# MoE routing on the vector engine: expert counts and ranks held in SBUF before the token gather

A Trainium2 kernel in raw Bass, reviewed for correctness before it was run.

## The reference

~~~python
import jax
import jax.numpy as jnp
from jax import lax
import numpy as np
D_MODEL = 1024
BATCH = 1
SEQ = 256
DEPTH = 2
HEAD_DIM = 64
HEADS_PER_MIXER = 4
N_MIXERS = 4
N_HEADS = N_MIXERS * HEADS_PER_MIXER
MIX_WIDTH = N_HEADS * HEAD_DIM
QKV_WIDTH = 3 * HEADS_PER_MIXER * HEAD_DIM
Q_BLOCK = 128
IDX_HEADS = 8
IDX_DIM = 64
DSA_TOPK = 256
DILATED_PAIRS = ((128, 1), (512, 4), (2048, 16))
MOBA_BLOCK = 256
MOBA_TOPK = 3
N_ALIBI_MIXERS = 3
N_ALIBI_HEADS = N_ALIBI_MIXERS * HEADS_PER_MIXER
ALIBI_MAX_EXP = 8.0
N_IN = N_MIXERS * QKV_WIDTH + IDX_HEADS * IDX_DIM + IDX_DIM + IDX_HEADS
D_FF = 2816
N_EXPERTS = 8
TOP_K_EXPERTS = 2
D_FF_EXPERT = 3584
EXPERT_BLOCK = 128
NORM_EPS = 1e-6
ADA_INIT_SCALE = 0.5
kernel_name = "hybrid_sb_dsa_dilated_moba_moe_block"
def _rmsnorm(x, g):
    xf = x.astype(jnp.float32)
    y = xf * lax.rsqrt(jnp.mean(xf * xf, axis=-1, keepdims=True) + NORM_EPS)
    return (y * g.astype(jnp.float32)).astype(x.dtype)
def _alibi_slopes(mixer_pos):
    idx = jnp.arange(HEADS_PER_MIXER, dtype=jnp.float32) * N_ALIBI_MIXERS + (mixer_pos + 1)
    return jnp.exp2(-ALIBI_MAX_EXP * idx / N_ALIBI_HEADS)
def _split_heads(p):
    b, l, _ = p.shape
    p = p.reshape(b, l, 3, HEADS_PER_MIXER, HEAD_DIM)
    return p[:, :, 0].transpose(0, 2, 1, 3), p[:, :, 1].transpose(0, 2, 1, 3), p[:, :, 2].transpose(0, 2, 1, 3)
def _qblock(a, i, axis):
    return lax.dynamic_slice_in_dim(a, i * Q_BLOCK, Q_BLOCK, axis=axis)
def _merge_blocks(out):
    nq, b, h, q, d = out.shape
    return out.transpose(1, 2, 0, 3, 4).reshape(b, h, nq * q, d)
def _stick_breaking_attention(q, k, v):
    b, h, l, dh = q.shape
    scale = dh ** -0.5
    kpos = jnp.arange(l)
    def block(i):
        qs = _qblock(q, i, 2)
        qpos = i * Q_BLOCK + jnp.arange(Q_BLOCK)
        z = jnp.einsum('bhqd,bhkd->bhqk', qs, k).astype(jnp.float32) * scale
        past = kpos[None, :] < qpos[:, None]
        log_1m = jnp.where(past, jax.nn.log_sigmoid(-z), 0.0)
        after = lax.cumsum(log_1m, axis=3, reverse=True) - log_1m
        a = jnp.where(past, jnp.exp(jax.nn.log_sigmoid(z) + after), 0.0)
        return jnp.einsum('bhqk,bhkd->bhqd', a.astype(v.dtype), v)
    return _merge_blocks(lax.map(block, jnp.arange(l // Q_BLOCK)))
def _dsa_attention(q, k, v, q_idx, k_idx, w_idx, slopes):
    b, h, l, dh = q.shape
    n_sel = min(DSA_TOPK, l // 4)
    scale = dh ** -0.5
    kpos = jnp.arange(l)
    def block(i):
        qs = _qblock(q, i, 2)
        qi = _qblock(q_idx, i, 1)
        wi = _qblock(w_idx, i, 1).astype(jnp.float32) * IDX_HEADS ** -0.5
        qpos = i * Q_BLOCK + jnp.arange(Q_BLOCK)
        rel = jax.nn.relu(jnp.einsum('bqhd,bkd->bqhk', qi, k_idx).astype(jnp.float32) * IDX_DIM ** -0.5)
        score = jnp.einsum('bqh,bqhk->bqk', wi, rel)
        score = jnp.where(kpos[None, None, :] <= qpos[None, :, None], score, -jnp.inf)
        sel_score, sel_idx = lax.top_k(score, n_sel)
        kg = jax.vmap(lambda kk, ii: kk[:, ii])(k, sel_idx)
        vg = jax.vmap(lambda vv, ii: vv[:, ii])(v, sel_idx)
        dist = (qpos[None, :, None] - sel_idx).astype(jnp.float32)
        s = jnp.einsum('bhqd,bhqsd->bhqs', qs, kg).astype(jnp.float32) * scale
        s = s - slopes[None, :, None, None] * dist[:, None]
        s = jnp.where(jnp.isfinite(sel_score)[:, None], s, -jnp.inf)
        p = jax.nn.softmax(s, axis=-1)
        return jnp.einsum('bhqs,bhqsd->bhqd', p.astype(v.dtype), vg)
    return _merge_blocks(lax.map(block, jnp.arange(l // Q_BLOCK)))
def _dilated_attention(q, k, v, slopes):
    b, h, l, dh = q.shape
    scale = dh ** -0.5
    def block(i):
        qs = _qblock(q, i, 2)
        qpos = i * Q_BLOCK + jnp.arange(Q_BLOCK)
        outs, lses = [], []
        for window, dilation in DILATED_PAIRS:
            dist = jnp.arange(window // dilation + 1) * dilation
            kpos = qpos[:, None] - dist[None, :]
            kidx = jnp.maximum(kpos, 0)
            kg = k[:, :, kidx]
            vg = v[:, :, kidx]
            s = jnp.einsum('bhqd,bhqnd->bhqn', qs, kg).astype(jnp.float32) * scale
            s = s - slopes[:, None, None] * dist.astype(jnp.float32)
            s = jnp.where(kpos >= 0, s, -jnp.inf)
            m = jnp.max(s, axis=-1, keepdims=True)
            e = jnp.exp(s - m)
            den = jnp.sum(e, axis=-1, keepdims=True)
            outs.append(jnp.einsum('bhqn,bhqnd->bhqd', e, vg.astype(jnp.float32)) / den)
            lses.append(m + jnp.log(den))
        wts = jax.nn.softmax(jnp.stack(lses), axis=0)
        return jnp.sum(wts * jnp.stack(outs), axis=0).astype(v.dtype)
    return _merge_blocks(lax.map(block, jnp.arange(l // Q_BLOCK)))
def _moba_attention(q, k, v, slopes):
    b, h, l, dh = q.shape
    scale = dh ** -0.5
    nb = -(-l // MOBA_BLOCK)
    pad = nb * MOBA_BLOCK - l
    kb = jnp.pad(k, ((0, 0), (0, 0), (0, pad), (0, 0))).reshape(b, h, nb, MOBA_BLOCK, dh)
    vb = jnp.pad(v, ((0, 0), (0, 0), (0, pad), (0, 0))).reshape(b, h, nb, MOBA_BLOCK, dh)
    blk_len = jnp.clip(l - jnp.arange(nb) * MOBA_BLOCK, 1, MOBA_BLOCK).astype(jnp.float32)
    k_mean = kb.astype(jnp.float32).sum(axis=3) / blk_len[:, None]
    n_slots = min(MOBA_TOPK, nb - 1)
    offs = jnp.arange(MOBA_BLOCK)
    gather = jax.vmap(jax.vmap(lambda t, ii: t[ii]))
    def block(i):
        qs = _qblock(q, i, 2)
        qpos = i * Q_BLOCK + jnp.arange(Q_BLOCK)
        own = (i * Q_BLOCK) // MOBA_BLOCK
        k_own = lax.dynamic_index_in_dim(kb, own, axis=2, keepdims=False)
        v_own = lax.dynamic_index_in_dim(vb, own, axis=2, keepdims=False)
        own_pos = own * MOBA_BLOCK + offs
        s_own = jnp.einsum('bhqd,bhxd->bhqx', qs, k_own).astype(jnp.float32) * scale
        s_own = s_own - slopes[:, None, None] * (qpos[:, None] - own_pos[None, :]).astype(jnp.float32)
        s_own = jnp.where(own_pos[None, :] <= qpos[:, None], s_own, -jnp.inf)
        scores = [s_own]
        sel = []
        if n_slots > 0:
            g = jnp.einsum('bhqd,bhnd->bhqn', qs.astype(jnp.float32), k_mean)
            g = jnp.where(jnp.arange(nb) < own, g, -jnp.inf)
            g_val, g_idx = lax.top_k(g, n_slots)
            for j in range(n_slots):
                bj = g_idx[..., j]
                sel.append(bj)
                kg = gather(kb, bj)
                pos = bj[..., None] * MOBA_BLOCK + offs
                s = jnp.einsum('bhqd,bhqxd->bhqx', qs, kg).astype(jnp.float32) * scale
                s = s - slopes[:, None, None] * (qpos[:, None] - pos).astype(jnp.float32)
                s = jnp.where(jnp.isfinite(g_val[..., j:j + 1]), s, -jnp.inf)
                scores.append(s)
        p = jax.nn.softmax(jnp.concatenate(scores, axis=-1), axis=-1).astype(v.dtype)
        out = jnp.einsum('bhqx,bhxd->bhqd', p[..., :MOBA_BLOCK], v_own)
        for j, bj in enumerate(sel):
            vg = gather(vb, bj)
            out = out + jnp.einsum('bhqx,bhqxd->bhqd', p[..., (j + 1) * MOBA_BLOCK:(j + 2) * MOBA_BLOCK], vg)
        return out
    return _merge_blocks(lax.map(block, jnp.arange(l // Q_BLOCK)))
def _token_mixer(h, w_in, g_heads, w_out):
    b, l, _ = h.shape
    p = h @ w_in
    cuts = [int(c) for c in np.cumsum([QKV_WIDTH] * N_MIXERS + [IDX_HEADS * IDX_DIM, IDX_DIM])]
    pa, pb, pc, pd, pqi, pki, pwi = jnp.split(p, cuts, axis=-1)
    o_a = _stick_breaking_attention(*_split_heads(pa))
    o_b = _dsa_attention(*_split_heads(pb), pqi.reshape(b, l, IDX_HEADS, IDX_DIM), pki, pwi, _alibi_slopes(0))
    o_c = _dilated_attention(*_split_heads(pc), _alibi_slopes(1))
    o_d = _moba_attention(*_split_heads(pd), _alibi_slopes(2))
    o = jnp.concatenate([o_a, o_b, o_c, o_d], axis=1)
    o = _rmsnorm(o, g_heads[None, :, None, :])
    o = o.transpose(0, 2, 1, 3).reshape(b, l, MIX_WIDTH)
    return o @ w_out
def _swiglu(h, wg, wu, wd):
    return (jax.nn.silu(h @ wg) * (h @ wu)) @ wd
def _moe_ffn(h, w_router, w_gate, w_up, w_down):
    t, d = h.shape
    logits = h.astype(jnp.float32) @ w_router.astype(jnp.float32)
    top_val, top_idx = lax.top_k(logits, TOP_K_EXPERTS)
    gate = jax.nn.softmax(top_val, axis=-1)
    n_assign = t * TOP_K_EXPERTS
    flat_e = top_idx.reshape(-1).astype(jnp.int32)
    flat_tok = jnp.arange(n_assign, dtype=jnp.int32) // TOP_K_EXPERTS
    flat_g = gate.reshape(-1)
    order = jnp.argsort(flat_e)
    e_s, tok_s, g_s = flat_e[order], flat_tok[order], flat_g[order]
    counts = jnp.bincount(flat_e, length=N_EXPERTS).astype(jnp.int32)
    padded = (counts + EXPERT_BLOCK - 1) // EXPERT_BLOCK * EXPERT_BLOCK
    pad_end = jnp.cumsum(padded)
    pad_start = pad_end - padded
    start = jnp.cumsum(counts) - counts
    dest = pad_start[e_s] + jnp.arange(n_assign, dtype=jnp.int32) - start[e_s]
    n_slots = -(-n_assign // EXPERT_BLOCK) * EXPERT_BLOCK + N_EXPERTS * EXPERT_BLOCK
    n_blocks = n_slots // EXPERT_BLOCK
    slot_tok = jnp.zeros((n_slots,), jnp.int32).at[dest].set(tok_s)
    block_e = jnp.minimum(jnp.searchsorted(pad_end, jnp.arange(n_blocks, dtype=jnp.int32) * EXPERT_BLOCK, side='right'), N_EXPERTS - 1)
    xs = h[slot_tok].reshape(n_blocks, EXPERT_BLOCK, d)
    def expert_block(args):
        xb, e = args
        return _swiglu(xb, w_gate[e], w_up[e], w_down[e])
    ys = lax.map(expert_block, (xs, block_e)).reshape(n_slots, d)
    y_assign = ys[dest] * g_s[:, None].astype(h.dtype)
    return jnp.zeros_like(h).at[tok_s].add(y_assign)
def setup_inputs(seed: int = 0) -> dict:
    key = jax.random.key(seed)
    ks = jax.random.split(key, 17)
    n_dense = (DEPTH + 1) // 2
    n_moe = DEPTH // 2
    f32 = jnp.float32
    def nrm(k, shape, fan_in):
        return jax.random.normal(k, shape, f32) * fan_in ** -0.5
    def gain(k, shape):
        return 1.0 + 0.02 * jax.random.normal(k, shape, f32)
    return {
        'x': jax.random.normal(ks[0], (BATCH, SEQ, D_MODEL), f32),
        'c': jax.random.normal(ks[1], (BATCH, D_MODEL), f32),
        'w_ada': nrm(ks[2], (DEPTH, D_MODEL, 6 * D_MODEL), D_MODEL) * ADA_INIT_SCALE,
        'b_ada': 0.02 * jax.random.normal(ks[3], (DEPTH, 6 * D_MODEL), f32),
        'g_mix': gain(ks[4], (DEPTH, D_MODEL)),
        'w_in': nrm(ks[5], (DEPTH, D_MODEL, N_IN), D_MODEL),
        'g_heads': gain(ks[6], (DEPTH, N_HEADS, HEAD_DIM)),
        'w_out': nrm(ks[7], (DEPTH, MIX_WIDTH, D_MODEL), MIX_WIDTH),
        'g_ffn': gain(ks[8], (DEPTH, D_MODEL)),
        'w_ff_gate': nrm(ks[9], (n_dense, D_MODEL, D_FF), D_MODEL),
        'w_ff_up': nrm(ks[10], (n_dense, D_MODEL, D_FF), D_MODEL),
        'w_ff_down': nrm(ks[11], (n_dense, D_FF, D_MODEL), D_FF),
        'w_router': nrm(ks[12], (n_moe, D_MODEL, N_EXPERTS), D_MODEL),
        'w_exp_gate': nrm(ks[13], (n_moe, N_EXPERTS, D_MODEL, D_FF_EXPERT), D_MODEL),
        'w_exp_up': nrm(ks[14], (n_moe, N_EXPERTS, D_MODEL, D_FF_EXPERT), D_MODEL),
        'w_exp_down': nrm(ks[15], (n_moe, N_EXPERTS, D_FF_EXPERT, D_MODEL), D_FF_EXPERT),
        'g_final': gain(ks[16], (D_MODEL,)),
    }
def reference(x, c, w_ada, b_ada, g_mix, w_in, g_heads, w_out, g_ffn, w_ff_gate, w_ff_up, w_ff_down, w_router, w_exp_gate, w_exp_up, w_exp_down, g_final):
    b, l, d = x.shape
    cond = jax.nn.silu(c)
    for layer in range(DEPTH):
        mod = (cond @ w_ada[layer] + b_ada[layer])[:, None, :]
        shift_m, scale_m, gate_m, shift_f, scale_f, gate_f = jnp.split(mod, 6, axis=-1)
        hm = _rmsnorm(x, g_mix[layer]) * (1 + scale_m) + shift_m
        x = x + gate_m * _token_mixer(hm, w_in[layer], g_heads[layer], w_out[layer])
        hf = _rmsnorm(x, g_ffn[layer]) * (1 + scale_f) + shift_f
        i = layer // 2
        if layer % 2 == 0:
            y = _swiglu(hf, w_ff_gate[i], w_ff_up[i], w_ff_down[i])
        else:
            y = _moe_ffn(hf.reshape(b * l, d), w_router[i], w_exp_gate[i], w_exp_up[i], w_exp_down[i]).reshape(b, l, d)
        x = x + gate_f * y
    return _rmsnorm(x, g_final)
_drawn_inputs = setup_inputs
def setup_inputs(seed=0):
    import zlib
    import numpy as np
    out = dict(_drawn_inputs(seed))
    spreads = {}
    factors = {'g_heads': 3.708, 'g_ffn': 3.318, 'g_final': 2.875}
    for name, (base, spread) in spreads.items():
        noise = np.random.default_rng([zlib.crc32(name.encode()), seed]).standard_normal(out[name].shape)
        drawn = base * np.exp(spread * noise) if base else spread * noise
        out[name] = jnp.asarray(drawn.astype(out[name].dtype))
    for name, factor in factors.items():
        out[name] = (out[name] * factor).astype(out[name].dtype)
    return out
~~~

## The kernel before

This version failed with a data race:

~~~text
PsumBankConflict: PSUM bank conflict (core 0): PE WRITE(bank1) and the earlier DVE READ(bank1) both use PSUM bank 1, partitions 0-31, and nothing orders them: the earlier instruction is DVE instruction #630 and engine PE is only synchronized with DVE instructions through #628. Two engines may not access one 2048-byte PSUM bank within the same 32-partition quadrant at the same time, reads included and whether or not their bytes overlap (here partitions 0-127 on DVE and 0-127 on PE): the bank is one single-ported RAM per partition and the hardware does not arbitrate. On trn2 the NEFF runs to completion and NRT reports TRAINIUM_NC_ERROR_TYPE_PSUM_COLLISION (NRT_EXEC_COMPLETED_WITH_ERR, code 1004), a colliding read can return corrupted data and a colliding Activation or DVE write is mostly dropped; measured for every pairing of a PE write, an Activation read or write and a DVE read or write in one block, clean across quadrants and across banks. Order the two with a semaphore wait, or put them on different banks. (neuron-cc's scheduler fences such pairs, in a pass concourse does not run; Tile serializes the accesses to each PSUM bank.)
[cut]
~~~

Parts that the change does not touch are left out, as marked.

~~~python
from contextlib import ExitStack
import numpy as np
import concourse.bass as bass
from concourse import mybir
F32 = mybir.dt.float32
I32 = mybir.dt.int32
U32 = mybir.dt.uint32
ALU = mybir.AluOpType
ACT = mybir.ActivationFunctionType
AX_X = mybir.AxisListType.X
P = 128
T = 256
D = 1024
KC = D // P
DEPTH = 2
HD = 64
NH = 4
MIX = 4
QKV = 3 * NH * HD
IH = 8
DSA_K = T // 4
FF = 2816
NE = 8
FE = 3584
EPS = 1e-6
CW = 512
HC = CW // 2
SLOTS = 7
FJ = -(-FF // CW)
ES = 4
EW = FE // ES
EH = EW // 2
ET = EW // P
KP = KC // 2
BIG = 1e30
ARENA = 8800
TAKEN = -3e38
SQ = P + T
ALIBI = 12
C_IDENT, C_ONES, C_TRIU, C_NEGTRI, C_NEGONES, C_SLOT = (i * P for i in range(6))
C_FIRST = 2 * P
C_STICK = C_SLOT + T
C_CAUSAL = C_STICK + SQ
C_IOTA = C_CAUSAL + SQ
C_END = C_IOTA + NE
ADA = 6 * D // CW
GATES = (4, 5, 10, 11)
STICK, SPARSE, DILATED, LOCAL = range(MIX)
SEQ = (STICK, DILATED, LOCAL, SPARSE)
SLOPE_NO = {SPARSE: 0, DILATED: 1, LOCAL: 2}
TOPK_STEPS = DSA_K // 8
# ... lines 52 to 155 left out
PLANS = [plan(l) for l in range(DEPTH)]
STREAM = stream()
BASE = len(STREAM)
SHIFT = -BASE % SLOTS
PLACE = {key: ((i + SHIFT) % SLOTS, (i + SHIFT) // SLOTS) for i, key in enumerate(STREAM)}
FIRST_USE = {s: min(u for a, u in PLACE.values() if a == s) for s in range(SLOTS)}
ADA_SPLIT = 6
def ada_after(l, at):
    i = STREAM.index(at) + 1
    out = []
    while i < len(STREAM) and STREAM[i][0] == "ada":
        out.append(STREAM[i])
        i += 1
    return out
ADA_ORDER = [k for k in STREAM if k[0] == "ada"]
ADA_NO = {k: n for n, k in enumerate(ADA_ORDER)}
CAPS = (64, 96, 160)
UNITS = {1: [("half", 0)], 2: [("half", 0), ("quarter", 64)], 3: [("wide", 0), ("quarter", 128)],
         4: [("wide", 0), ("wide", 128)]}
ITEMS = {n: sum(2 if kind == "wide" else 1 for kind, _ in units) for n, units in UNITS.items()}
def constants():
    p = np.arange(P)[:, None]
    j = np.arange(P)[None, :]
    ct = np.zeros((P, C_END), np.float32)
    ct[:, C_IDENT:C_IDENT + P] = p == j
    ct[:, C_TRIU:C_TRIU + P] = p <= j
    ct[:, C_NEGTRI:C_NEGTRI + P] = -(p >= j).astype(np.float32)
    ct[:, C_NEGONES:C_NEGONES + P] = -1
    ct[:, C_ONES:C_ONES + P] = 1
    ct[:, C_SLOT:C_SLOT + T] = np.arange(1, T + 1)
    q = np.arange(T)[None, :]
    ct[:, C_STICK:C_STICK + T] = np.where(p < q, 0, -BIG)
    ct[:, C_STICK + T:C_STICK + SQ] = np.where(p < j, 0, -BIG)
    dist = np.concatenate([p - j, p + P - q], axis=1)
    ct[:, C_CAUSAL:C_CAUSAL + SQ] = np.where(dist >= 0, 0, -BIG)
    ct[:, C_IOTA:C_IOTA + NE] = np.arange(NE)
    windows = sum(((dist >= 0) & (dist % s == 0) & (dist <= w)).astype(np.float64)
                  for w, s in ((128, 1), (512, 4), (2048, 16)))
    bt = np.zeros((P, ALIBI, SQ), np.float32)
    for s, mixer in enumerate(SEQ[1:]):
        for h in range(NH):
            slope = 2.0 ** (-8.0 * (h * 3 + SLOPE_NO[mixer] + 1) / ALIBI)
            seen = windows if mixer == DILATED else (dist >= 0).astype(np.float64)
            bt[:, s * NH + h] = np.where(seen > 0, slope * dist - np.log(np.maximum(seen, 1)), BIG)
    return ct, bt
def build(nc, x, c, w_ada, b_ada, g_mix, w_in, g_heads, w_out, g_ffn, w_ff_gate, w_ff_up, w_ff_down,
          w_router, w_exp_gate, w_exp_up, w_exp_down, g_final, ctab_in, btab_in, out):
    with ExitStack() as ctx:
        def sb(name, shape, dt=F32):
            return ctx.enter_context(nc.sbuf_tensor(name, shape, dt))
        def sem(name):
            return ctx.enter_context(nc.semaphore(name))
        ring = sb("ring", [P, SLOTS, KC * CW])
        ct = sb("ct", [P, C_END])
        bt = sb("bt", [P, ALIBI, SQ])
        xs = sb("xs", [P, 2, D])
        xn = sb("xn", [P, 2, D])
        hT = sb("hT", [P, KC, T])
        gates = sb("gates", [P, 2, D])
        acc = sb("acc", [P, CW])
        rows = sb("rows", [P, P])
        rows2 = sb("rows2", [24, P])
        cols = sb("cols", [P, 152])
        cond = sb("cond", [P, KC])
        mcol = sb("mcol", [P, DEPTH, 48])
        acol = sb("acol", [P, DEPTH, 2, KC])
        st = sb("st", [P, 64])
        epst = sb("epst", [P, 2])
        arena = sb("arena", [P, ARENA])
        class At:
            at = 0
        def part(n):
            At.at += n
            assert At.at <= ARENA
            return arena[:, At.at - n:At.at]
        qkT = part(2 * 4 * T).rearrange("p (b t n) -> p b t n", b=2, t=4)
        iq = part(4 * T).rearrange("p (t n) -> p t n", t=4)
        vAB = part(2 * 2 * T).rearrange("p (m b n) -> p m b n", m=2, b=2)
        vCD = iq.rearrange("p (m b) n -> p m b n", m=2)
        ik = part(T)
        sc = part(2 * SQ).rearrange("p (b n) -> p b n", b=2)
        selm = part(SQ)
        zb = part(NH * SQ).rearrange("p (h n) -> p h n", h=NH)
        eb = part(NH * SQ).rearrange("p (h n) -> p h n", h=NH)
        relu = zb[:, 0:2]
        neg = eb[:, 0:2]
        ex = eb[:, 2:4]
        pt = zb[:, 0:2]
        sq = zb[:, 2:4].rearrange("p h n -> p (h n)")[:, 0:2 * T].rearrange("p (b n) -> p b n", b=2)
        iw = part(16).rearrange("p (b h) -> p b h", b=2)
        v8 = part(8)
        mn = part(24).rearrange("p (b h) -> p b h", b=2)
        den = part(24).rearrange("p (b h) -> p b h", b=2)
        rden = part(24).rearrange("p (b h) -> p b h", b=2)
        At.at = 0
        ffT = part(2 * 4 * T).rearrange("p (b t n) -> p b t n", b=2, t=4)
        fsg = part(2 * T).rearrange("p (b n) -> p b n", b=2)
        At.at = 0
        ys = part(2 * D).rearrange("p (q n) -> p q n", q=2)
        yacc = part(2 * D).rearrange("p (b n) -> p b n", b=2)
        sel = part(2 * 2 * T).rearrange("p (b n) -> p b n", b=2)
        selg = part(2 * T).rearrange("p (b n) -> p b n", b=2)
        selgT = part(2 * T).rearrange("p (q n) -> p q n", q=2)
        lg = part(2 * NE).rearrange("p (b e) -> p b e", b=2)
        top = part(2 * NE).rearrange("p (b e) -> p b e", b=2)
        topi = sb("topi", [P, 2, 8], U32)
        topf = part(2 * NE).rearrange("p (b e) -> p b e", b=2)
        oh = part(4 * NE).rearrange("p (b k e) -> p b k e", b=2, k=2)
        at = part(4 * NE).rearrange("p (b k e) -> p b k e", b=2, k=2)
        chosen = part(2 * NE).rearrange("p (b e) -> p b e", b=2)
        gt = part(8).rearrange("p (b e) -> p b e", b=2)
        pos = part(2 * (NE + 1)).rearrange("p (b r) -> p b r", b=2)
        gate = part(2 * (NE + 1)).rearrange("p (b r) -> p b r", b=2)
        total = part(NE)
        first = part(4 * 12).rearrange("p (a r) -> p a r", a=4)
        place = part(2 * 2 * 2).rearrange("p (h b k) -> p h b k", h=2, b=2)
        route = part(2 * (NE + 1)).rearrange("p (a r) -> p a r", a=2)
        wr = arena[:, ARENA - KC * NE:].rearrange("p (c e) -> p c e", c=KC)
        route_i = sb("route_i", [P, 2, NE + 1], I32)
        flat = ring.rearrange("p s n -> p (s n)")
        eg = flat[:, 0:KC * EW].rearrange("p (c n) -> p c n", c=KC)
        eu = flat[:, KC * EW:2 * KC * EW].rearrange("p (c n) -> p c n", c=KC)
        ed = flat[:, 2 * KC * EW:2 * KC * EW + ET * D].rearrange("p (c n) -> p c n", c=ET)
        TAIL = 2 * KC * EW + ET * D
        xall = flat[:, TAIL:TAIL + KC * 3 * T].rearrange("p (c n) -> p c n", c=KC)
        xsT = hT
        moe = bt.rearrange("p a n -> p (a n)")[:, D:]
        sg = moe[:, 0:2 * EH].rearrange("p (b n) -> p b n", b=2)
        hs = moe[:, 2 * EH:4 * EH].rearrange("p (b n) -> p b n", b=2)
        hsT = moe[:, 4 * EH:4 * EH + 2 * EW].rearrange("p (b n) -> p b n", b=2)
        def class_of(eng, r):
            return eng.value_load(route_i[0:1, 1, bass.ds(r, 1)], min_val=1, max_val=4)
        gfin = bt[:, 0:3, :].rearrange("p a n -> p (a n)")[:, 0:D]
        bank = [ctx.enter_context(nc.psum_tensor(f"bank{i}", [P, CW], F32)) for i in range(8)]
        full = [sem(f"full{i}") for i in range(SLOTS)]
        s_const, s_const2 = sem("const_in"), sem("late_const_in")
        s_tab, s_x, s_rows = sem("tables_in"), sem("x_in"), sem("rows_in")
        s_wr, s_gfin, s_out = sem("router_in"), sem("gfinal_in"), sem("out_done")
        setup_t, setup_c = sem("setup_transposed"), sem("setup_copied")
        cond_r = sem("cond_ready")
        acc_r, ada_p, ada_c = sem("ada_sums"), sem("ada_product"), sem("ada_copied")
        ss_r, sq_r, xn_r = sem("square_sums"), sem("root"), sem("xn_ready")
        tr_p, tr_v, tr_a = sem("transposed"), sem("transposed_copied_v"), sem("transposed_copied_a")
        proj_p, proj_c = sem("projected"), sem("projected_copied")
        is_p, is_a, is_v = sem("index_scores"), sem("index_relu"), sem("index_sum")
        z_p, z_v, sp_r = sem("stick_scores"), sem("stick_scores_copied"), sem("stick_softplus")
        ze_a = sem("stick_exp_ln")
        suf_p, stT_v, stA_a = sem("stick_suffix"), sem("stick_log_weights"), sem("stick_weights")
        s_p, n_v, e_a = sem("scores"), sem("biased_scores"), sem("exponentials")
        pt_p, pt_c = sem("weights_transposed"), sem("weights_copied")
        o_p, o_v = sem("mixer_output"), sem("mixer_output_copied")
        hr_v, hq_a, on_v = sem("head_square_sums"), sem("head_roots"), sem("heads_normed")
        wo_p, x_v = sem("mixed"), sem("x_updated")
        gu_p, sg_a, h_v, y_p = sem("gate_up"), sem("silu"), sem("hidden"), sem("ffn_out")
        r_p, r_v, r_a, route_v = sem("router_product"), sem("router_step"), sem("router_exp"), sem("routed")
        sel_v, gat_p, xall_a, xsT_v = sem("one_hots"), sem("gathered"), sem("gathered_a"), sem("expert_tokens")
        full_g = [sem(f"gate_in{i}") for i in range(KP)]
        full_u = [sem(f"up_in{i}") for i in range(KP)]
        full_d = [sem(f"down_in{i}") for i in range(3)]
        g_used, u_used, d_used = sem("gate_pieces_used"), sem("up_pieces_used"), sem("down_pieces_used")
        eg_p, eu_p, esg_a, eh_v = sem("expert_gate"), sem("expert_up"), sem("expert_silu"), sem("expert_hidden")
        et_p, et_a, ey_p = sem("expert_hidden_t"), sem("expert_hidden_t_copied"), sem("expert_out")
        selg_v, sgt_p, sgt_v = sem("scatter_weights"), sem("scatter_transposed"), sem("scatter_matrix")
        ys_a, ys_v, sct_p = sem("expert_out_copied_a"), sem("expert_out_copied_v"), sem("scattered")
        yzero_v, yacc_v = sem("banks_cleared"), sem("y_summed")
        dv, fin_a, fin_v = sem("vector_chain"), sem("final_act"), sem("final_ready")
        ident = ct[:, C_IDENT:C_IDENT + P]
        ones = ct[:, C_ONES:C_ONES + P]
        def slot(key, n):
            return ring[:, PLACE[key][0], 0:KC * n].rearrange("p (c n) -> p c n", c=KC)
        def slot_rows(key, nr):
            return ring[:, PLACE[key][0], 0:nr * D].rearrange("p (c n) -> p c n", c=nr)
        def arrived(eng, key):
            s, u = PLACE[key]
            eng.wait_ge(full[s], 16 * (u - FIRST_USE[s] + 1))
        def released(key):
            kind, l, i = key
            turn = SEQ.index(i) if kind in ("qk", "v") else 0
            return {"ada": (ada_p, ADA_NO.get(key, 0) + 1), "idxq": (proj_p, 25 * l + 4), "idxkw": (proj_p, 25 * l + 5),
                    "qk": (proj_p, 25 * l + 9 + 5 * turn), "v": (proj_p, 25 * l + 10 + 5 * turn),
                    "wout": (wo_p, 4 * l + 3 + i), "ffg": (gu_p, min(4 * i + 4, FF // P)),
                    "ffu": (gu_p, min(4 * i + 4, FF // P)), "ffd": (y_p, i + 1 + 3 * (i == FJ - 1))}[kind]
        def released_by(lo, hi):
            return [released(key) for key in STREAM[-SLOTS:] if PLACE[key][0] * KC * CW < hi
                    and (PLACE[key][0] + 1) * KC * CW > lo]
        def done(n, i):
            return i + 1 if i < ITEMS[n] - 1 else 4
        def share(n, i):
            return 1 if i < ITEMS[n] - 1 else 5 - ITEMS[n]
        def before_last(n, i):
            return 1 if i < ITEMS[n] - 2 else 5 - ITEMS[n]
        def norm_no(l, which):
            return 3 * l + which
        def ff_tiles(j):
            return (min(FF, (j + 1) * CW) - j * CW) // P
        block = ctx.enter_context(nc.Block())
        @block.sync
        def _(sp):
            def source(key):
                kind, l, i = key
                kview = lambda w, a, b: w[:, a:b].rearrange("(c p) n -> p c n", p=P)
                if kind == "ada":
                    return kview(w_ada[l], i * CW, (i + 1) * CW), slot(key, CW)
                if kind == "idxq":
                    return kview(w_in[l], MIX * QKV, MIX * QKV + CW), slot(key, CW)
                if kind == "idxkw":
                    a = MIX * QKV + CW
                    return kview(w_in[l], a, a + HD + IH), slot(key, HD + IH)
                if kind == "qk":
                    return kview(w_in[l], i * QKV, i * QKV + CW), slot(key, CW)
                if kind == "v":
                    return kview(w_in[l], i * QKV + CW, (i + 1) * QKV), slot(key, T)
                if kind == "wout":
                    return kview(w_out[l], i * CW, (i + 1) * CW), slot(key, CW)
                n = ff_tiles(i)
                if kind == "ffd":
                    return (w_ff_down[0, i * CW:i * CW + n * P, :].rearrange("(c p) n -> p c n", p=P),
                            slot_rows(key, n))
                return kview((w_ff_gate if kind == "ffg" else w_ff_up)[0], i * CW, i * CW + n * P), slot(key, n * P)
            def load(key):
                s, u = PLACE[key]
                n = STREAM.index(key)
                if n >= SLOTS:
                    sp.wait_ge(*released(STREAM[n - SLOTS]))
                src, dst = source(key)
# ... lines 381 to 428 left out
        def _(pe):
# ... lines 430 to 480 left out
            for l in range(DEPTH):
# ... lines 482 to 552 left out
                def score(n):
                    m, h = 1 + n // NH, n % NH
                    N = ALIBI * l + n
# ... lines 556 to 564 left out
                def turn_weights(n):
                    N = ALIBI * l + n
# ... lines 567 to 720 left out
            ALL = range(ET)
            def step(r, J, n):
                A = UNITS[n][0]
                B = UNITS[n][1] if len(UNITS[n]) > 1 else None
# ... lines 725 to 806 left out
        def _(ve):
            ts, tt, stt = nc.vector.tensor_scalar, nc.vector.tensor_tensor, nc.vector.scalar_tensor_tensor
            ttr = nc.vector.tensor_tensor_reduce
            count = {}
# ... lines 811 to 818 left out
            def ada_sum(key, chunks=None):
# ... lines 820 to 822 left out
                for k in chunks or range(end):
                    if k:
                        ins = stt(acc[:, :], w[:, k, :], cond[:, k:k + 1], acc[:, :], ALU.mult, ALU.add)
                    else:
                        ve.wait_ge(cond_r, 1)
                        if n:
                            ve.wait_ge(ada_p, n)
                        arrived(ve, key)
                        ins = ts(acc[:, :], w[:, 0, :], cond[:, 0:1], None, ALU.mult)
                    if k < end - 1:
                        then(ins)
                    else:
                        signal(ins, acc_r)
            def ada_take(key):
# ... lines 837 to 849 left out
                if i // 2 in (1, 4):
                    then(ins)
                    w = i // 2 // 4
                    g0 = 96 + 16 * w + 8 * l + 4 * (i % 2)
                    ins = stt(acol[:, l, w, 4 * (i % 2):4 * (i % 2) + 4], part, 1.0, cols[:, g0:g0 + 4],
                              ALU.add, ALU.mult)
                signal(ins, ada_c)
# ... lines 857 to 868 left out
            def norm(no, b):
                ve.wait_ge(sq_r, 2 * no + b + 1)
                then(nc.vector.reciprocal(st[:, 4 + b:5 + b], st[:, 2 + b:3 + b]))
                signal(ts(xn[:, b, :], xs[:, b, :], st[:, 4 + b:5 + b], None, ALU.mult), xn_r)
            def turned(no):
                l, which = no // 3, no % 3
                if which != 1:
                    own(ada_c)
                for k in (0, 1, 4, 5):
# ... lines 878 to 880 left out
                    if which == 1:
                        ins = ts(hT[:, k, :], src, cols[:, 128 + 8 * l + k:129 + 8 * l + k], None, ALU.mult)
                    else:
                        w = which // 2
                        ins = ts(hT[:, k, :], src, acol[:, l, w, k:k + 1],
                                 mcol[:, l, 24 * w + k:24 * w + k + 1], ALU.mult, ALU.add)
                    signal(ins, tr_v)
# ... lines 888 to 901 left out
            def biased(l, n):
                N = ALIBI * l + n
# ... lines 904 to 932 left out
                    return
                hh = slice(NH * (s - 1), NH * s)
                then(nc.vector.reciprocal(rden[:, :, hh], den[:, :, hh]))
                signal(tt(dst.rearrange("p b (h d) -> p b h d", h=NH),
                          bank[3][:, :].rearrange("p (b h d) -> p b h d", b=2, h=NH),
                          rden[:, :, hh].unsqueeze(3).to_broadcast([P, 2, NH, HD]), ALU.mult), o_v)
                head_sums(m, dst)
            def index_sum(l, h):
                ve.wait_ge(is_a, IH * l + h + 1)
                if h:
                    own(is_v)
                elif l == 0:
                    ve.wait_ge(s_const2, 16)
                before = sc[:, 0, :] if h else ct[:, C_CAUSAL:C_CAUSAL + SQ]
                r = relu[:, h % 2, :]
                stt(sc[:, 0, 0:P], r[:, 0:P], iw[:, 0, h:h + 1], before[:, 0:P], ALU.mult, ALU.add)
                signal(stt(sc[:, 0, P:SQ], r[:, P:SQ], iw[:, 1, h:h + 1], before[:, P:SQ], ALU.mult, ALU.add), is_v)
            def top8(t):
                if t == 0:
                    own(is_v)
                a, b = sc[:, t % 2, :], sc[:, 1 - t % 2, :]
                for lo, hi in ((0, P), (P, SQ)):
                    then(nc.vector.max(v8, a[:, lo:hi]))
                    then(nc.vector.match_replace(b[:, lo:hi], v8, a[:, lo:hi], TAKEN))
                if t == TOPK_STEPS - 1:
                    then(ts(selm, sc[:, 0, :], TAKEN / 2, BIG, ALU.is_gt, ALU.mult))
            for l in range(DEPTH):
                if l == 0:
                    norm(0, 0)
                norm(2 * l, 1)
                turned(norm_no(l, 0))
                for what, n in PLANS[l]:
                    if what == "sum":
                        ada_take_all([ADA_ORDER[ADA_NO["ada", l, n] - 1]])
                        ada_sum(("ada", l, n), range(0, KC // 2))
                    elif what == "rest":
                        ada_sum(("ada", l, n), range(KC // 2, KC))
                    elif what == "is":
                        index_sum(l, n)
                    elif what == "z":
                        ve.wait_ge(z_p, NH * l + n + 1)
                        if n == 0:
                            own(is_v)
                        signal(tt(zb[:, n, :], bank[4 + n][:, 0:SQ], ct[:, C_STICK:C_STICK + SQ], ALU.add), z_v)
                    elif what == "topk":
                        top8(n)
                    elif what == "sp":
                        own(z_v)
                        ve.wait_ge(ze_a, 3 * l + 3)
                        for h in range(NH):
                            signal(stt(eb[:, h, :], zb[:, h, :], 0.0, eb[:, h, :], ALU.max, ALU.add), sp_r)
                    elif what == "suf":
                        own(sp_r)
                        ve.wait_ge(suf_p, NH * l + n + 1)
                        signal(tt(zb[:, n, :], zb[:, n, :], bank[4 + n][:, 0:SQ], ALU.add), stT_v)
                    elif what == "score":
                        biased(l, n)
                    elif what == "turn":
                        weights_out(l, n)
                    elif what == "out":
                        mixer_out(l, n)
                ada_take_all([("ada", 1, 11) if l else ("ada", 0, 9)])
                ve.wait_ge(hq_a, l + 1)
                then(nc.vector.reciprocal(st[:, 8:40], st[:, 8:40]))
                for m in range(MIX):
                    o = xn[:, :, m * T:(m + 1) * T].rearrange("p b (a d) -> p b a d", d=HD)
                    roots = st[:, 8:40].rearrange("p (b a) -> p b a", b=2)[:, :, m * NH:(m + 1) * NH]
                    signal(tt(o, o, roots.unsqueeze(3).to_broadcast([P, 2, NH, HD]), ALU.mult), on_v)
                turned(norm_no(l, 1))
                for n in range(4):
                    ve.wait_ge(wo_p, 4 * l + n + 1)
                    add_to_x(0, n % 2, n // 2, n)
                    if n == 2:
                        norm(2 * l + 1, 0)
                own(x_v)
                norm(2 * l + 1, 1)
                turned(norm_no(l, 2))
                if l == 0:
                    n = 0
                    for j in range(FJ):
                        if j >= 2:
                            ve.wait_ge(y_p, j - 1)
                        for t in range(ff_tiles(j)):
                            ve.wait_ge(sg_a, n + 1)
                            signal(tt(ffT[:, j % 2, t, :], fsg[:, n % 2, :], bank[n % 2][:, T:2 * T], ALU.mult), h_v)
                            n += 1
                            if t % 2 == 0:
                                ada(ada_after(l, ("ffu", 0, j))[t // 2:t // 2 + 1], wait=False)
                    ada_take_all([("ada", 1, 8)])
                    for n in range(4):
                        ve.wait_ge(y_p, FJ + n)
                        add_to_x(1, n % 2, n // 2, n)
                        if n == 2:
                            norm(2, 0)
                    own(x_v)
            slots = ct[:, C_SLOT:C_SLOT + T]
            ve.wait_ge(r_p, 1)
            signal(nc.vector.memset(first, 0.0), dv)
            then(nc.vector.tensor_copy(lg, bank[0][:, 0:2 * NE].rearrange("p (b e) -> p b e", b=2)))
            for b in range(2):
                then(nc.vector.max(top[:, b, :], lg[:, b, :]))
                then(nc.vector.max_index(topi[:, b, :], top[:, b, :], lg[:, b, :]))
            then(nc.vector.tensor_copy(topf, topi[:, :, :]))
            for b in range(2):
                for k in range(2):
                    then(ts(oh[:, b, k, :], ct[:, C_IOTA:C_IOTA + NE], topf[:, b, k:k + 1], None, ALU.is_equal))
            signal(tt(chosen, oh[:, :, 0, :], oh[:, :, 1, :], ALU.add), sel_v)
            signal(tt(gt[:, :, 0], top[:, :, 1], top[:, :, 0], ALU.subtract), r_v)
            own(sel_v)
            ve.wait_ge(r_p, 2)
            cum = bank[1][:, 0:2 * NE].rearrange("p (b e) -> p b e", b=2)
            then(nc.vector.tensor_copy(first[:, 0, 5:12], bank[1][:, 2 * NE:3 * NE - 1]))
            for n in range(3):
                then(tt(first[:, n + 1, 4:12], first[:, n, 4:12], first[:, n, 4 - (1 << n):12 - (1 << n)], ALU.add))
            starts = first[:, 3, 4:12]
            then(tt(pos[:, :, 0:NE], cum, starts.unsqueeze(1).to_broadcast([P, 2, NE]), ALU.add))
            then(tt(at, oh, pos[:, :, 0:NE].unsqueeze(2).to_broadcast([P, 2, 2, NE]), ALU.mult))
            then(nc.vector.tensor_reduce(place[:, 0], at, AX_X, ALU.add))
            then(ts(place[:, 1], place[:, 0], -float(T), None, ALU.add))
            for k in range(2):
                for h in range(2):
                    for b in range(2):
                        dst, p_ = sel[:, b, h * T:(h + 1) * T], place[:, h, b, k:k + 1]
                        if k:
                            ins = stt(dst, slots, p_, dst, ALU.is_equal, ALU.add)
                        else:
                            ins = ts(dst, slots, p_, None, ALU.is_equal)
                        if (h, b) != (1, 1) or k == 0:
                            signal(ins, dv)
                if k == 0:
                    own(dv)
            signal(ins, sel_v)
            signal(tt(pos[:, :, 0:NE], cum, chosen, ALU.mult), dv)
            then(ts(total, bank[1][:, 2 * NE:3 * NE], float(CAPS[0]), 1.0, ALU.is_gt, ALU.add))
            for cap in CAPS[1:]:
                then(stt(total, bank[1][:, 2 * NE:3 * NE], float(cap), total, ALU.is_gt, ALU.add))
            signal(nc.vector.memset(route, 0.0), dv)
            signal(nc.vector.memset(pos[:, :, NE:NE + 1], 0.0), dv)
            signal(nc.vector.memset(gate[:, :, NE:NE + 1], 0.0), dv)
            own(dv)
            signal(nc.vector.tensor_copy(route[:, 0, 0:NE], starts), dv)
            then(nc.vector.tensor_copy(route[:, 1, 0:NE], total))
            signal(nc.vector.tensor_copy(route_i[:, :, :], route), route_v)
            own(route_v)
            ve.wait_ge(r_a, 1)
            then(ts(gt[:, :, 2], gt[:, :, 1], 1.0, None, ALU.add))
            then(nc.vector.reciprocal(gt[:, :, 2], gt[:, :, 2]))
            then(tt(gt[:, :, 3], gt[:, :, 1], gt[:, :, 2], ALU.mult))
            for b in range(2):
                then(ts(gate[:, b, 0:NE], oh[:, b, 0, :], gt[:, b, 2:3], None, ALU.mult))
                then(stt(gate[:, b, 0:NE], oh[:, b, 1, :], gt[:, b, 3:4], gate[:, b, 0:NE], ALU.mult, ALU.add))
            signal(nc.vector.memset(xall[:, :, 2 * T:], 0.0), dv)
            for k in range(0, KC, 2):
                ve.wait_ge(gat_p, k + 1)
                signal(ts(xall[:, k, 0:2 * T], bank[k][:, :], acol[:, 1, 1, k:k + 1], mcol[:, 1, 24 + k:25 + k],
                          ALU.mult, ALU.add), dv)
            own(dv)
            ve.wait_ge(xall_a, KC // 2)
            def window(r):
                t0 = 0 if isinstance(r, int) else \
                    ve.value_load(route_i[0:1, 0, bass.ds(r, 1)], min_val=0, max_val=2 * T)
                nc.vector.tensor_copy(xsT[:, :, :], xall[:, :, bass.ds(t0, T)]).then_inc(xsT_v, 1)
            def scatter_weights(r):
                for b in range(2):
                    last = ts(selg[:, b, :], slots, pos[:, b, bass.ds(r, 1)], gate[:, b, bass.ds(r, 1)],
                              ALU.is_equal, ALU.mult)
                last.then_inc(selg_v, 1)
            def clear_banks():
                for i in range(4):
                    last = nc.vector.memset(bank[4 + i][:, :], 0.0)
                last.then_inc(yzero_v, 1)
            def up_ready(J, n, i):
                if i == ITEMS[n] - 1:
                    ve.wait_ge(u_used, 4 * J + 4)
                else:
                    ve.wait_ge(eu_p, 3 * J + (i + 1 if i < ITEMS[n] - 2 else 3))
            def step(J, n):
                i = 0
                for kind, _ in UNITS[n]:
                    for c in range(2 if kind == "wide" else 1):
                        ve.wait_ge(esg_a, 4 * J + done(n, i))
                        up_ready(J, n, i)
                        rows_, o = (slice(64, P), bank[2]) if kind == "quarter" else (slice(0, P), bank[1])
                        tt(hs[rows_, i % 2, :], sg[rows_, i % 2, :], o[rows_, 0:EH], ALU.mult).then_inc(eh_v, share(n, i))
                        i += 1
            def expert_end(r, n):
                window(r + 1)
                tiles = 2 if n > 2 else 1
                ve.wait_ge(sgt_p, r + 1)
                last = nc.vector.tensor_copy(selgT[:, 0:tiles, :].rearrange("p q n -> p (q n)"), bank[0][:, 0:tiles * T])
                if n > 1:
                    ve.wait_ge(d_used, 3 * ES * r + 3 * ES)
                if n in (2, 3):
                    s0, q = (64, 0) if n == 2 else (0, 1)
                    for c in range(4):
                        last = nc.vector.tensor_copy(ys[s0:s0 + 32, q, c * T:(c + 1) * T],
                                                     bank[6][32 * c:32 * c + 32, 0:T])
                elif n == 4:
                    for hf in range(2):
                        last = nc.vector.tensor_copy(ys[:, 1, hf * CW:(hf + 1) * CW], bank[6 + hf][:, :])
                last.then_inc(ys_v, 1)
            window(0)
            clear_banks()
            scatter_weights(0)
            signal(nc.vector.memset(ys, 0.0), dv)
            signal(nc.vector.memset(yacc, 0.0), yacc_v)
            with ve.Fori(0, NE) as r:
                which = class_of(ve, r)
                for n in range(1, 5):
                    with ve.If(which == n):
                        with ve.Fori(0, ES) as s:
                            step(r * ES + s, n)
                        expert_end(r, n)
                ve.wait_ge(yacc_v, 4 * r + 1)
                for b in range(2):
                    for hf in range(2):
                        ve.wait_ge(sct_p, 4 * r + 2 * b + hf + 1)
                        y_ = yacc[:, b, hf * CW:(hf + 1) * CW]
                        tt(y_, y_, bank[4 + 2 * b + hf][:, :], ALU.add).then_inc(yacc_v, 1)
                clear_banks()
                scatter_weights(r + 1)
            ve.wait_ge(yacc_v, 4 * NE + 1)
            for b in range(2):
                then(tt(yacc[:, b, :], yacc[:, b, :], gates[:, 1, :], ALU.mult))
                signal(tt(xs[:, b, :], xs[:, b, :], yacc[:, b, :], ALU.add), x_v)
            own(x_v)
            ve.wait_ge(s_gfin, 16)
            for b in range(2):
                ve.wait_ge(sq_r, 9 + b)
                then(nc.vector.reciprocal(st[:, 4 + b:5 + b], st[:, 2 + b:3 + b]))
                stt(xn[:, b, :], xs[:, b, :], st[:, 4 + b:5 + b], gfin, ALU.mult, ALU.mult).then_inc(fin_v, 1)
        @block.scalar
        def _(ae):
            act = nc.scalar.activation
            eps, one = epst[:, 0:1], epst[:, 1:2]
            def norm(no, x_ready):
                if no in (2, 4):
                    act(st[:, 5 + no // 2:6 + no // 2], epst[:, 1:2], ACT.Sqrt)
                for b in range(2):
                    x_ready(b)
                    act(xn[:, b, :], xs[:, b, :], ACT.Square, accum_out=st[:, b:b + 1]).then_inc(ss_r, 1)
                    ae.wait_ge(ss_r, 2 * no + b + 1)
                    act(st[:, 2 + b:3 + b], st[:, b:b + 1], ACT.Sqrt, bias=eps, scale=1.0 / D).then_inc(sq_r, 1)
            def turned(no, scales):
                l, which = no // 3, no % 3
                ae.wait_ge(ada_c, ADA_NO[scales] + 1)
# ... lines 1179 to 1189 left out
            def copied(l, g):
                G = 25 * l + g
# ... lines 1192 to 1195 left out
                elif g == 4:
                    act(ik, o[:, 0:T], ACT.Copy)
                    ins = act(iw.rearrange("p b h -> p (b h)"), o[:, T:T + 2 * IH], ACT.Copy,
                              scale=float(HD ** -0.5 * IH ** -0.5))
                else:
                    s, t = divmod(g - 5, 5)
# ... lines 1202 to 1207 left out
            def exps(l, n):
                N = ALIBI * l + n
# ... lines 1210 to 1320 left out
def kernel(**inputs):
# ... lines 1322 to 1328 left out
    args = [nc.dram_tensor(n, a.shape, F32, kind="ExternalInput").ap() for n, a in arrays.items()]
    args.append(nc.dram_tensor("out", (1, T, D), F32, kind="ExternalOutput").ap())
# ... lines 1331 to 1334 left out
~~~

## The change

The routing stage of the MoE layer turns per-expert counts and running ranks, which the tensor engine leaves in PSUM bank 1, into sorted slot positions, scatter ranks and a size class per expert. This version copies all 24 columns of that product into a small SBUF tile, `counts`, as soon as they arrive. Every later routing step takes `cum` and `sums` from that tile. The tensor engine can then reuse bank 1 for the gather while the vector engine finishes routing.

~~~diff
--- before.py
+++ after.py
@@ -266,8 +266,9 @@
         gt = part(8).rearrange("p (b e) -> p b e", b=2)
         pos = part(2 * (NE + 1)).rearrange("p (b r) -> p b r", b=2)
         gate = part(2 * (NE + 1)).rearrange("p (b r) -> p b r", b=2)
         total = part(NE)
+        counts = part(3 * NE)
         first = part(4 * 12).rearrange("p (a r) -> p a r", a=4)
         place = part(2 * 2 * 2).rearrange("p (h b k) -> p h b k", h=2, b=2)
         route = part(2 * (NE + 1)).rearrange("p (a r) -> p a r", a=2)
         wr = arena[:, ARENA - KC * NE:].rearrange("p (c e) -> p c e", c=KC)
@@ -1039,10 +1040,12 @@
             signal(tt(chosen, oh[:, :, 0, :], oh[:, :, 1, :], ALU.add), sel_v)
             signal(tt(gt[:, :, 0], top[:, :, 1], top[:, :, 0], ALU.subtract), r_v)
             own(sel_v)
             ve.wait_ge(r_p, 2)
-            cum = bank[1][:, 0:2 * NE].rearrange("p (b e) -> p b e", b=2)
-            then(nc.vector.tensor_copy(first[:, 0, 5:12], bank[1][:, 2 * NE:3 * NE - 1]))
+            then(nc.vector.tensor_copy(counts, bank[1][:, 0:3 * NE]))
+            cum = counts[:, 0:2 * NE].rearrange("p (b e) -> p b e", b=2)
+            sums = counts[:, 2 * NE:3 * NE]
+            then(nc.vector.tensor_copy(first[:, 0, 5:12], sums[:, 0:NE - 1]))
             for n in range(3):
                 then(tt(first[:, n + 1, 4:12], first[:, n, 4:12], first[:, n, 4 - (1 << n):12 - (1 << n)], ALU.add))
             starts = first[:, 3, 4:12]
             then(tt(pos[:, :, 0:NE], cum, starts.unsqueeze(1).to_broadcast([P, 2, NE]), ALU.add))
@@ -1062,11 +1065,11 @@
                 if k == 0:
                     own(dv)
             signal(ins, sel_v)
             signal(tt(pos[:, :, 0:NE], cum, chosen, ALU.mult), dv)
-            then(ts(total, bank[1][:, 2 * NE:3 * NE], float(CAPS[0]), 1.0, ALU.is_gt, ALU.add))
+            then(ts(total, sums, float(CAPS[0]), 1.0, ALU.is_gt, ALU.add))
             for cap in CAPS[1:]:
-                then(stt(total, bank[1][:, 2 * NE:3 * NE], float(cap), total, ALU.is_gt, ALU.add))
+                then(stt(total, sums, float(cap), total, ALU.is_gt, ALU.add))
             signal(nc.vector.memset(route, 0.0), dv)
             signal(nc.vector.memset(pos[:, :, NE:NE + 1], 0.0), dv)
             signal(nc.vector.memset(gate[:, :, NE:NE + 1], 0.0), dv)
             own(dv)
~~~

## The check

The check is the build for the chip, then a run in the instruction-level simulator with its race detector on. The run must end, and the outputs must be finite and agree with the reference within bounds. The ways it can end:

A. it passes
B. a data race: two accesses to the same memory (SBUF, PSUM or DRAM) that nothing orders, a PSUM bank conflict among them
C. a semaphore race: a wait that different increments can meet, or an increment or clear that is not ordered with a wait and can change what the wait sees
D. deadlock or hang: instructions wait on each other for ever, whether the build finds the cycle, the simulator stops, or the run times out
E. NaN or inf turns up in an output or on the way
F. wrong values: finite, but they differ from the reference by more than the check allows
G. a read of memory that was never written or still holds another tile's data, or an access out of bounds
H. the build refuses the kernel: no space, an operand or instruction that the hardware rules do not allow, or a check of the builder such as low-precision accumulation
I. the chip stops the program with an error

## The review, before the run

**Bank 1, the place that failed before.** PE writes the routing product there and DVE waits with `ve.wait_ge(r_p, 2)`. In the old version the gather started after the second `sel_v`. DVE still read bank 1 after that signal, in `tt(pos[:, :, 0:NE], cum, chosen, ALU.mult)` and in the three `total` steps. The report fits: PE was ordered through DVE #628, which would be the last one-hot, and the read was #630.

Now the only routing read is `then(nc.vector.tensor_copy(counts, bank[1][:, 0:3 * NE]))`. It precedes `signal(ins, sel_v)` in the same in-order stream and the chain waits on it. PE's wait on that signal therefore covers it. Searching the rest of the routing block for `bank[1]` finds no other read; `cum`, `sums`, `starts` and `total` are all SBUF.

**Other banks at the gather.** Bank 0 was read into `lg` under `then`, before the first `sel_v`. Even banks are drained by DVE after `gat_p` k+1 and odd ones by ACT. `clear_banks` on banks 4 to 7 follows `own(dv)` and `ve.wait_ge(xall_a, KC // 2)`, so ACT's reads of 5 and 7 are ordered. `window(0)` signals `xsT_v` after both waits, which gives PE an edge for banks 0 to 3. The PE wait itself is in the part left out.

**Arena space.** Sizes up to `total` sum to 6324. `counts` takes 6324 to 6348, and `first`, `place` and `route` end at 6422. `wr` begins at 8736 and the limit is 8800, so the assert holds and `wr` is not touched. The shifted tiles remain inside the old `sq` area, 6272 to 6784. That area was already reused at this point, so no new lifetime overlap arises.

**Initialisation and shapes.** Columns 0 to 15 are ranks and 16 to 23 are sums; the old code read the same 24 columns. `sums[:, 0:NE - 1]` is 7 wide into `first[:, 0, 5:12]`, also 7. `cum` keeps shape [P, 2, 8]. `first` is zeroed and waited for, and shifts of 1, 2 and 4 read columns from 3, 2 and 0. The exclusive prefix is right.

**Same-engine order.** `counts` is followed by a chain wait before its first use. `pos` is overwritten only after `at` has consumed it under `then`. `own(dv)` precedes the copies into `route` and every later use of `pos`. The extra `dv` increment goes through the counting helper, and all visible waits on `dv` are `own(dv)` on this engine.

**Values.** Ranks are 1-based and `slots` runs from 1 to 256. `place[:, 1]` subtracts 256, so 512 assignments fill 512 columns. Window starts are at most 512 and `xall` has 768 columns with a zeroed tail. Classes run from 1 to 4. Entry NE has zero rank and gate, so `scatter_weights(r + 1)` is harmless on the last trip.

**Ring reuse.** `xall` occupies 21504 to 27648 of 28672 columns, past the expert weights, which end at 21504. The tail memset follows `r_p` 2, after PE's output projection.

**Expert loop.** `window(r + 1)` overwrites `xsT` only after the last `u_used` value 16r+16. `selg` is rewritten after `sgt_p` r+1. `yacc_v` runs 1, 5, ..., 33, matching `4 * r + 1` and the final wait.

**Least trust.** The earlier run stopped at the gather, so that report says nothing of what follows: the ACT half of `xall`, the PE expert steps, and the four class branches. Much of that is in the lines left out. A second unordered pair could sit there, but nothing visible points to one.

Chances: A 0.68, B 0.12, C 0.03, D 0.04, E 0.01, F 0.07, G 0.02, H 0.02, I 0.01.

Forecast: A

## The result

The version failed with a data race.

~~~text
RaceCondition: Single-core race (core 0)
WRITE(bank4) without proper synchronization with prior op READ(bank4) which is DVE instruction #667, but this WRITE is only synchronized with DVE instructions through #666.
Prior Instruction I-5165 : DVE TensorTensor wait:S[scattered]>=R[DVE_tmp_5161] out=[dt.float32@arena_set+2048:[[8800, 128], [1, 512]]] in=[dt.float32@arena_set+2048:[[8800, 128], [1, 512]], dt.float32@bank4_set:[[512, 128], [1, 512]]] op=AluOpType.add  update:S[y_summed]++1
Current Instruction I-5178 : DVE Memset out=[dt.float32@bank4_set:[[512, 128], [1, 512]]] mode=Const constant=0 
~~~

## The repair

A later version passed the same check. Against the failing version:

~~~diff
--- before.py
+++ after.py
@@ -1146,18 +1146,19 @@
                         with ve.Fori(0, ES) as s:
                             step(r * ES + s, n)
                         expert_end(r, n)
                 ve.wait_ge(yacc_v, 4 * r + 1)
                 for b in range(2):
                     for hf in range(2):
                         ve.wait_ge(sct_p, 4 * r + 2 * b + hf + 1)
                         y_ = yacc[:, b, hf * CW:(hf + 1) * CW]
                         tt(y_, y_, bank[4 + 2 * b + hf][:, :], ALU.add).then_inc(yacc_v, 1)
+                ve.wait_ge(yacc_v, 4 * r + 5)
                 clear_banks()
                 scatter_weights(r + 1)
             ve.wait_ge(yacc_v, 4 * NE + 1)
             for b in range(2):
                 then(tt(yacc[:, b, :], yacc[:, b, :], gates[:, 1, :], ALU.mult))
                 signal(tt(xs[:, b, :], xs[:, b, :], yacc[:, b, :], ALU.add), x_v)
             own(x_v)
             ve.wait_ge(s_gfin, 16)
             for b in range(2):
~~~

## Why

**The fault.** It is a write-after-read on one engine, in the DVE expert loop. Each trip adds four PSUM banks into `yacc` and then clears the same banks:

`tt(y_, y_, bank[4 + 2 * b + hf][:, :], ALU.add).then_inc(yacc_v, 1)`

`clear_banks()`

No wait on `yacc_v` stands between the last add and the first memset. The waits inside the add loop are on `sct_p`, which PE raises. They order PE's scatter before each add, but not an add before a later DVE write. The checker does not accept program order on DVE as ordering.

**The instructions.** The report's READ writes arena column 2048. `ys` fills columns 0 to 2047, so this is `yacc` with b = 0, hf = 0, which reads bank 4. The WRITE is the first memset of `clear_banks`.

**The trip, counted.** This count leaves out waits, branches and register loads. In the old report PE was ordered through #628, taken as the last one-hot, which signals `sel_v`. The new `counts` copy moves that to #629. Then:

- the `cum` times `chosen` product is #630, and the three `total` steps are #631 to #633
- the three memsets are #634 to #636, and the copies into `route` and `route_i` are #637 to #639
- `gt` takes #640 to #642 and `gate` takes #643 to #646
- the `xall` tail memset is #647, and the four scalings are #648 to #651
- `window(0)` is #652, `clear_banks()` is #653 to #656, and `scatter_weights(0)` is #657 and #658
- the memsets of `ys` and `yacc` are #659 and #660

A class 1 expert has one item per step over `ES` = 4 steps, #661 to #664. Its `expert_end` has two copies, #665 and #666, and the second raises `ys_v`. The first add is then #667, exactly as reported, in trip r = 0. Class 2 would put it at #675.

"Only synchronized … through #666" fits too. The copy that raises `ys_v` is #666, and DVE learns of it through PE's `sct_p`. The PE lines are left out, so that route is inferred. The adds are #667 to #670 and the bank 4 memset is #671.

**Why the old wait did not help.** `ve.wait_ge(yacc_v, 4 * r + 1)` in the next trip waits for exactly these four adds. It comes after `clear_banks()`, too late for the banks. It orders the next trip's sums into `yacc`, not this trip's clearing of the banks.

**The repair.** It is one line, `ve.wait_ge(yacc_v, 4 * r + 5)` before `clear_banks()`. The memset of `yacc` gives 1 and each trip gives 4, so after trip r the value is 1 + 4(r + 1) = 4r + 5. All four adds must complete before any bank is cleared, on every trip. That is a real ordering, not a silenced check. The wait before the adds of the next trip asks for the same value, so it now adds no order there.

**The change under review** did not create this fault; the loop is untouched. The earlier run stopped at the gather's bank 1 conflict. This run got past that conflict, and the later version passed with `counts` in place.

**Not settled.** The tool names only bank 4. By the code, banks 5 to 7 have the same unordered pair; no report shows it.

## On a chip

Harm on a chip is doubtful and nothing shown measures it. The Trainium skill's "VectorE: DVE Perf Modes" measures stale data for read-after-write between consecutive DVE instructions and says one intervening DVE op removes it; here the hazard is write-after-read, and by the code three DVE instructions stand between each bank's read and its memset. The PSUM collision in the skill is between two engines, or between two TensorE writes, so it does not apply to this pair.

## The review in hindsight

The step that fell short is the one that ends at "`yacc_v` runs 1, 5, ..., 33, matching `4 * r + 1` and the final wait." The totals are right, but the review checked the values and not where the wait stands. A matching count does not show that the adds are ordered against everything after them. In the code, `clear_banks()` follows the four adds directly, and the next `yacc_v` wait comes in the following trip or, after the last trip, behind the loop.

The other gap is beside the banks paragraph, which is right as far as it goes: "`clear_banks` on banks 4 to 7 follows `own(dv)`". That covers the call before the loop. The second call, inside the loop, was never traced, although it is printed in full.

Listing the last reader of bank 4 before that call gives an add on the same engine, with only `sct_p` waits in between. The review did apply the same-engine rule to the routing block, in its "Same-engine order" paragraph, and stopped there. The routing code waits through `then` and `own`, while the expert loop uses bare `.then_inc`, so the loop was where the rule needed checking.

The point of least trust was put on the ACT and PE steps and the class branches, much of it left out, while the fault lay in printed DVE lines. The review was right that the earlier report "says nothing of what follows", and right about bank 1.

## What to carry to other kernels

When a race fix lets a run go further, code that no run has reached is as suspect as the changed lines; trace it in full. For each semaphore, check where the wait stands as well as its value: a wait with the right count that comes after the overwrite does not protect what was overwritten. Treat a buffer cleared or refilled by the engine that has just read it as needing a wait that covers that read, or an explicit drain, since the earlier wait for the producing engine's data does not cover it. Check every call of a helper such as `clear_banks`, above all the one inside the loop.
